# A change to a kernel

A Trainium2 kernel in Tile for eight cores. Each change is traced through the code before it is run; then its result is given, and at the end why.

## The inputs

From the reference program:

~~~python
D_MODEL = 1024
BATCH = 1
SEQ = 1024
DEPTH = 1
BRANCH_WIDTH = D_MODEL // 2
HEAD_DIM = 64
N_BRANCH = 4
CONV_WIDTH_A = BRANCH_WIDTH
CONV_K = 3
NSA_HEADS = BRANCH_WIDTH // HEAD_DIM
NSA_KV_GROUPS = 2
NSA_REP = NSA_HEADS // NSA_KV_GROUPS
NSA_WIDTH = NSA_HEADS * HEAD_DIM
KV_WIDTH = NSA_KV_GROUPS * HEAD_DIM
CMP_BLOCK = 32
CMP_STRIDE = 16
SLC_BLOCK = 64
SLC_TOPN = 16
WIN = 512
Q_BLOCK = 128
NEG = -1e30
FORCE = 1e6
POOL_WINDOWS = (2, 4, 8, 16)
POOL_GROUPS = len(POOL_WINDOWS)
POOL_GROUP_DIM = BRANCH_WIDTH // POOL_GROUPS
POOL_WIDTH = BRANCH_WIDTH
SGU_CHUNK = 128
SGU_GROUPS = 4
SGU_WIDTH = BRANCH_WIDTH
SGU_GROUP_DIM = SGU_WIDTH // SGU_GROUPS
D_FF = 2816
FF_CONV_K = 3
RMS_EPS = 1e-6
IN_SPLITS = (CONV_WIDTH_A, CONV_WIDTH_A, CONV_WIDTH_A, NSA_WIDTH, 6 * KV_WIDTH, 3 * NSA_HEADS,
             POOL_WIDTH, 2 * SGU_WIDTH, N_BRANCH * D_MODEL)
N_IN = sum(IN_SPLITS)
kernel_name = 'hybrid_gated_parallel_mixer'
_drawn_inputs = setup_float32
def setup_float32(seed: int = 0) -> dict:
    key = jax.random.key(0)
    k = jax.random.split(key, 20)
    f32 = jnp.float32
    nrm = lambda kk, shape: jax.random.normal(kk, shape, f32)
    L = DEPTH
    return {
        'x': nrm(k[0], (BATCH, SEQ, D_MODEL)),
        'norm1_g': 1.0 + 0.1 * nrm(k[1], (L, D_MODEL)),
        'w_in': nrm(k[2], (L, D_MODEL, N_IN)) * D_MODEL ** -0.5,
        'conv_a_w': nrm(k[3], (L, CONV_K, CONV_WIDTH_A)) * CONV_K ** -0.5,
        'qk_norm_g': 1.0 + 0.1 * nrm(k[4], (L, 4, HEAD_DIM)),
        'cmp_pe': 0.5 * nrm(k[5], (L, 2, CMP_BLOCK, HEAD_DIM)),
        'cmp_w1': nrm(k[6], (L, 2, CMP_BLOCK * HEAD_DIM, HEAD_DIM)) * (CMP_BLOCK * HEAD_DIM) ** -0.5,
        'cmp_w2': nrm(k[7], (L, 2, HEAD_DIM, HEAD_DIM)) * HEAD_DIM ** -0.5,
        'pool_w': nrm(k[8], (L, POOL_GROUPS, POOL_GROUP_DIM, POOL_GROUP_DIM)) * POOL_GROUP_DIM ** -0.5,
        'pool_scale': 1.0 + 0.1 * nrm(k[9], (L, POOL_WIDTH)),
        'sgu_norm_g': 1.0 + 0.1 * nrm(k[10], (L, SGU_WIDTH)),
        'sgu_w': nrm(k[11], (L, SGU_GROUPS, SGU_CHUNK, SGU_CHUNK)) * SGU_CHUNK ** -0.5,
        'sgu_b': 1.0 + 0.1 * nrm(k[12], (L, SGU_GROUPS, SGU_CHUNK)),
        'w_branch': nrm(k[13], (L, N_BRANCH, BRANCH_WIDTH, D_MODEL)) * BRANCH_WIDTH ** -0.5,
        'w_o': nrm(k[14], (L, D_MODEL, D_MODEL)) * D_MODEL ** -0.5,
        'norm2_g': 1.0 + 0.1 * nrm(k[15], (L, D_MODEL)),
        'w_up': nrm(k[16], (L, D_MODEL, 2 * D_FF)) * D_MODEL ** -0.5,
        'conv_ff_w': nrm(k[17], (L, FF_CONV_K, D_FF)) * FF_CONV_K ** -0.5,
        'w_down': nrm(k[18], (L, D_FF, D_MODEL)) * D_FF ** -0.5,
    }
def setup_float32(seed=0):
    import zlib
    import numpy as np
    out = dict(_drawn_inputs(seed))
    spreads = {}
    factors = {'qk_norm_g': 8.0, 'sgu_norm_g': 2.76}
    for name, (base, spread) in spreads.items():
        noise = np.random.default_rng([zlib.crc32(name.encode()), seed]).standard_normal(out[name].shape)
        drawn = base * np.exp(spread * noise) if base else spread * noise
        out[name] = __import__('jax').numpy.asarray(drawn.astype(out[name].dtype))
    for name, factor in factors.items():
        out[name] = (out[name] * factor).astype(out[name].dtype)
    return out
def setup_inputs():
    return {k: jnp.asarray(v).astype(jnp.bfloat16) for k, v in setup_float32(0).items()}
~~~

## The kernel

This version passes the check below. Parts that the changes do not touch are left out, as marked.

~~~python
import ml_dtypes
import numpy as np
from contextlib import ExitStack
from concourse import bass, mybir
from concourse.libnrt import PhysicalAddress, get_dma_mask_from_physical, logical_to_physical_core_id
F32 = mybir.dt.float32
BF = mybir.dt.bfloat16
ACT = mybir.ActivationFunctionType
OP = mybir.AluOpType
AX = mybir.AxisListType
GROUPS = [list(range(8))]
NEG = -1e30
# ... lines 13 to 15 left out
def _consts():
    p = np.arange(128)[:, None]
    f = np.arange(128)[None, :]
    ident = (p == f).astype(np.float32)
# ... lines 20 to 29 left out
    main = np.concatenate([mu, mut, me, met, tril, mc, mct], axis=1)
# ... lines 31 to 33 left out
    aux = np.zeros((8, 128, 28), np.float32)
# ... lines 35 to 41 left out
def kernel(tc, ins, outs):
    nc = tc.nc
    out = outs[0]
    V, S, PE, PL = nc.vector, nc.scalar, nc.tensor, nc.gpsimd
# ... lines 46 to 48 left out
    d_main = nc.inline_tensor(bf(main_np), name="c_main")
# ... lines 50 to 52 left out
    pid = nc.sync.partition_id()
# ... lines 54 to 60 left out
    def dma(o, i, eng=None, chain=0, after=None):
        ins_ = (eng or nc.sync).dma_start(out=o, in_=i)
        if after is not None:
            tc.add_manual_dep(ins_.ins, after.ins.name, dep, reason="behind the exchange")
        if chain:
            if len(wq) >= chain:
                tc.add_manual_dep(ins_.ins, wq[-chain].ins.name, dep, reason="throttle")
            wq.append(ins_)
        return ins_
    CH = 3
    with ExitStack() as es:
# ... lines 72 to 74 left out
        wk = p1.enter_context(tc.sbuf_pool(name="wk", bufs=1))
# ... lines 76 to 78 left out
        def mmt(nm="mm"):
            return pp.tile([128, 512], F32, name=nm, tag="mm", bufs=6)
        def tpt(nm="tp"):
            return pp.tile([128, 1024], BF, name=nm, tag="tp", bufs=1)
        xt = cst.tile([128, 1024], BF, name="xt")
        ident = cst.tile([128, 128], BF, name="ident")
        prg = cst.tile([8, 128], BF, name="prg")
        g1t = cst.tile([128, 8], F32, name="g1t")
# ... lines 87 to 89 left out
        prow = cst.tile([64, 128], BF, name="prow")
        V.memset(prow[:], 0.0)
        prf = cst.tile([128, 64], F32, name="prf")
# ... lines 93 to 98 left out
        PL.memset(mhalf[:], -0.5)
        def whalf(nm):
            return wp.tile([128, 2048], BF, name=nm, tag="W")
        def wcols(nm, c0, n, ch=CH, after=None):
            r = []
            for u in range(2):
                v_ = whalf("%s_%d" % (nm, u))[:, 0:4 * n].rearrange("p (k n) -> p k n", k=4)
                dma(v_, w_in[512 * u:512 * u + 512, bass.ds(c0, n) if not isinstance(c0, int) else slice(c0, c0 + n)].rearrange("(k p) n -> p k n", p=128), chain=ch, after=after)
                r += [v_[:, k, :] for k in range(4)]
            return r
        w_kva = wcols("w_kva", 2048, 512, 0)
        w_kvb = wcols("w_kvb", 2560, 280, 0)
        wac = cst.tile([128, 8, 5, 64], BF, name="wac")
        def load_wac(i, **kw):
            c0 = (512, 1024, 0, 2840)[i]
            dma(wac[:, :, i, :], w_in[:, bass.ds(pid * 64 + c0, 64)].rearrange("(k p) n -> p k n", p=128), **kw)
        load_wac(0)
        load_wac(1)
        cmain = cst.tile([128, 5 * 128 + 512 + 1024], BF, name="cmain")
        MU, MUT, ME, MET, TRIL = [cmain[:, i * 128:(i + 1) * 128] for i in range(5)]
        MC = cmain[:, 640:1152].rearrange("p (i n) -> p i n", i=8)
        MCT = cmain[:, 1152:2176]
        aux = cst.tile([128, 28], F32, name="aux")
        anyv = aux[:, 0:8]
        R1 = cst.tile([128, 8, 262], BF, name="R1")
        R2 = cst.tile([128, 8, 384], BF, name="R2")
        H = cst.tile([128, 8, 8, 128], BF, name="H")
        TG = cst.tile([128, 8, 4, 128], BF, name="TG")
        ACr = cst.tile([128, 8, 128], BF, name="ACr")
        OB = cst.tile([128, 8, 64], BF, name="OB")
        KC = cst.tile([128, 128], BF, name="KC")
# ... lines 130 to 136 stand in the diff
            inc = cc.remote_dma_broadcast_einops(dst, src, remote_sem=cc.sems[i], **kw)
            cc.wait_inc(cc.sems[i], inc, acquire=acq)
        A2A = dict(rearrange="R p S f -> S p R f")
        AG = dict(repeat="R p f -> S p R f")
        w1bd = wk.tile([128, 32, 128], BF, name="w1bd", tag="Pm0")
        V.memset(w1bd[0:64, :, 64:128], 0.0)
        PL.memset(w1bd[64:128, :, 0:64], 0.0)
        pe_n = cst.tile([32, 2, 64], BF, name="pe_n")
        w2t = cst.tile([128, 128], BF, name="w2t")
        V.memset(w2t[:], 0.0)
        order = [0, 2, 3, 1]
        ident2 = cst.tile([128, 128], BF, name="ident2")
        V.tensor_scalar(out=ident2[:], in0=ident[:], scalar1=2.0, scalar2=None, op0=OP.mult)
        tp = tpt()
        PE.transpose(tp[:, 0:8], prg[:], ident[0:8, 0:8])
        V.tensor_copy(g1t[:], tp[:, 0:8])
        g1 = g1t[:].unsqueeze(2)
        st = cst.tile([128, 2], F32, name="st")
        rst = cst.tile([128, 1], F32, name="rst")
        junk = wk.tile([128, 1024], BF, name="junk", tag="t2")
        S.activation(junk[:], xt[:], ACT.Square, accum_out=st[:, 0:1])
        V.tensor_scalar(out=st[:, 1:2], in0=st[:, 0:1], scalar1=1.0 / 1024, scalar2=1e-6, op0=OP.mult, op1=OP.add)
        r0pow = PL.tensor_tensor(out=rst[:], in0=st[:, 1:2], in1=mhalf[:, 0:1], op=OP.pow)
        hn = wk.tile([128, 1024], BF, name="hn", tag="t1")
# ... lines 161 to 177 stand in the diff
                            (20, ins["pool_scale"][0].rearrange("(k p) -> k p", p=128))):
                dma(prow[r0:r0 + src.shape[0], :], src, eng=nc.gpsimd)
            dma(prow[32:36, 0:64], ins["qk_norm_g"][0], eng=nc.gpsimd)
            for u in range(2):
                dma(prow[36:39, 64 * u:64 * u + 64], ins["conv_a_w"][0], eng=nc.gpsimd)
        kva, kvb = mmt("kva"), mmt("kvb")
        for k in range(8):
            PE.matmul(kva[:], hM[k], w_kva[k], start=k == 0, stop=k == 7)
        cvn = wk.tile([128, 2, 2, 64], BF, name="cvn")
        S.copy(cvn[:].rearrange("p g i d -> p i g d"), kva[:, 0:256].rearrange("p (i g d) -> p i g d", i=2, g=2))
        for k in range(8):
            PE.matmul(kvb[:, 0:280], hM[k], w_kvb[k], start=k == 0, stop=k == 7)
        B1 = wk.tile([128, 8, 262], BF, name="B1", tag="B1")
        B2 = wk.tile([64, 8, 384], BF, name="B2", tag="B2")
        with tc.issue_after(r0pow.ins):
            PL.memset(B1[:, :, 192:193], 1.0)
            PL.memset(B1[:, :, 257:258], 1.0)
            PL.memset(B1[:, :, 261:262], 0.0)
        tpc = pp.tile([128, 1024], BF, name="tpc", tag="o", bufs=1)
        for g in range(2):
            kv_end = PE.transpose(tpc[:, g * 128:(g + 1) * 128], cvn[:, g].rearrange("p i d -> p (i d)"), ident[:])
        V.tensor_copy(B1[:, 0:4, 0:128], tpc[:, 0:128].unsqueeze(1).to_broadcast([128, 4, 128]))
        V.tensor_copy(B1[:, 4:8, 0:128], tpc[:, 128:256].unsqueeze(1).to_broadcast([128, 4, 128]))
        for g in range(2):
            S.copy(B1[:, 4 * g:4 * g + 4, 128:192], kva[:, 384 + 64 * g:448 + 64 * g].unsqueeze(1).to_broadcast([128, 4, 64]))
        ge = wk.tile([128, 24], F32, name="ge")
        S.activation(ge[:], kvb[:, 256:280], ACT.Exp, scale=-1.0)
        V.tensor_scalar(out=ge[:], in0=ge[:], scalar1=1.0, scalar2=None, op0=OP.add)
        V.reciprocal(ge[:], ge[:])
        V.tensor_copy(B1[:, :, 258:261], ge[:].rearrange("p (h c) -> p h c", h=8))
        V.tensor_copy(B1[:, 0:4, 193:257], kvb[:, 128:192].unsqueeze(1).to_broadcast([128, 4, 64]))
# ... lines 209 to 215 stand in the diff
        dma(KC[64:67, :], d_kc[:, :])
# ... lines 217 to 222 stand in the diff
        S.activation(sq[:, 10:12, :], kvb[:, 0:128].rearrange("p (g d) -> p g d", g=2), ACT.Square)
        def rsq(a, b):
            V.tensor_reduce(out=rq[:, a:b], in_=sq[:, a:b, :], axis=AX.X, op=OP.add)
            V.tensor_scalar(out=rq[:, a:b], in0=rq[:, a:b], scalar1=1.0 / 64, scalar2=1e-6, op0=OP.mult, op1=OP.add)
            PL.tensor_tensor(out=rq[:, a:b], in0=rq[:, a:b], in1=mhalf[:, 0:b - a], op=OP.pow)
        qn = wk.tile([128, 8, 64], BF, name="qn")
        kn = wk.tile([128, 4, 64], BF, name="kn")
        rsq(8, 12)
        V.tensor_tensor(out=kn[:, 0:2, :], in0=kva[:, 256:384].rearrange("p (g d) -> p g d", g=2),
                        in1=rq[:, 8:10].unsqueeze(2).to_broadcast([128, 2, 64]), op=OP.mult)
        V.tensor_tensor(out=kn[:, 2:4, :], in0=kvb[:, 0:128].rearrange("p (g d) -> p g d", g=2),
# ... lines 234 to 240 stand in the diff
            with tc.issue_after(q_last.ins):
                PE.transpose(tp[:, 0:64], prow[:], ident[0:64, 0:64])
            V.tensor_copy(prf[:], tp[:, 0:64])
            V.tensor_scalar(out=prf[0:64, 32:33], in0=prf[0:64, 32:33], scalar1=0.125, scalar2=None, op0=OP.mult)
            V.tensor_scalar(out=prf[:, 8:16], in0=prf[:, 8:16], scalar1=0.5, scalar2=None, op0=OP.mult)
            S.activation(sq[:, 0:8, :], qps[:].rearrange("p (h d) -> p h d", h=8), ACT.Square)
            rsq(0, 8)
            V.tensor_tensor(out=qn[:], in0=qps[:].rearrange("p (h d) -> p h d", h=8),
                            in1=rq[:, 0:8].unsqueeze(2).to_broadcast([128, 8, 64]), op=OP.mult)
            yield
            tpk = tpt("tpk")
            with tc.issue_after(q_last.ins):
                for i in range(4):
                    PE.transpose(tpk[0:64, i * 128:(i + 1) * 128], kn[:, i, :], ident[:])
            for i in range(4):
                ty, g = i // 2, i % 2
                o_, i_ = B2[:, 4 * g:4 * g + 4, 128 + 128 * ty:256 + 128 * ty], tpk[0:64, i * 128:(i + 1) * 128].unsqueeze(1).to_broadcast([64, 4, 128])
                V.tensor_scalar(out=o_, in0=i_, scalar1=prf[0:64, 34 + ty:35 + ty], scalar2=None, op0=OP.mult)
            yield
            yield
            tpq = pp.tile([128, 1024], BF, name="tpq", tag="o", bufs=1)
            for h in range(8):
                PE.transpose(tpq[0:64, h * 128:(h + 1) * 128], qn[:, h, :], ident[:])
            S.activation(B2[:, :, 0:128], tpq[0:64, :].rearrange("p (h s) -> p h s", h=8), ACT.Copy, scale=prf[0:64, 32:33])
            xchg(cc1, 1, R2[0:64], B2[:], [R2[0:64]], **A2A)
            yield
        ACs = wk.tile([128, 8, 128], BF, name="ACs")
        ub = wk.tile([128, 514], F32, name="ub")
# ... lines 269 to 285 stand in the diff
                if hb == 0:
                    S.copy(ub[hi, 0:2], ub[lo, 512:514])
                    S.copy(wac[:, :, 4, :], wac[:, :, 2, :])
            for hb in range(2):
                p_bp = mmt("pbp")
                me_, ot = (lo, hi) if hb == 0 else (hi, lo)
                for k in range(8):
                    PE.matmul(p_bp[:], wac[:, k, 2 + hb:4 + hb, :], H[:, 4 * hb:4 * hb + 4, k, :], start=k == 0, stop=k == 7)
                    if k % 4 == 3:
                        yield
                S.copy(pl[ot, 16:528], p_bp[ot])
                S.copy(ab[me_], p_bp[me_])
                if hb == 0:
                    S.copy(pl[lo, 0:16], pl[hi, 512:528])
        def mix(a_, b_, na=1, nb=1):
            for n_, _ in enumerate(a_):
# ... lines 302 to 323 stand in the diff
        dma(poolw[64:128], ins["pool_w"][0].rearrange("g (u c) d -> c (g u) d", u=2), after=a2a2)
        hid = wk.tile([128, 64], BF, name="hid")
        def cmp_head():
            S.copy(w1bd[0:64, :, 0:64], w1c[0:64])
            V.tensor_copy(w1bd[64:128, :, 64:128], w1c[64:128])
            peT = cst.tile([128, 32], BF, name="peT")
            tpp = tpt("tpp")
            with tc.issue_after(ac_last[0].ins):
                PE.transpose(tpp[:, 0:32], pe_n[:].rearrange("l j d -> l (j d)"), ident[0:32, 0:32])
            V.tensor_copy(peT[:], tpp[:, 0:32])
            yield
            pb = mmt("pb")
            for l in range(32):
                PE.matmul(pb[:, 0:1], w1bd[:, l, :], peT[:, l:l + 1], start=l == 0, stop=l == 31)
            peb = cst.tile([128, 2], F32, name="peb")
            V.tensor_copy(peb[:, 0:1], pb[:, 0:1])
            V.tensor_scalar(out=peb[:, 1:2], in0=pb[:, 0:1], scalar1=0.5, scalar2=None, op0=OP.mult)
            yield
            CT = wk.tile([128, 1024], BF, name="CT", tag="t1")
            V.tensor_copy(CT[:].rearrange("p (r s) -> p r s", r=8), R1[:, :, 0:128])
            yield
            hc = mmt("hc")
            for l in range(32):
                PE.matmul(hc[:, 0:63], w1bd[:, l, :], CT[:, l:l + 16 * 62 + 1:16], start=l == 0, stop=l == 31)
            ct = wk.tile([128, 64], F32, name="ct")
            th = wk.tile([128, 64], F32, name="th")
            S.activation(th[:, 0:63], hc[:, 0:63], ACT.Tanh, scale=0.5, bias=peb[:, 1:2])
            V.tensor_scalar(out=ct[:, 0:63], in0=hc[:, 0:63], scalar1=peb[:, 0:1], scalar2=0.5, op0=OP.add, op1=OP.mult)
            V.scalar_tensor_tensor(out=hid[:, 0:63], in0=th[:, 0:63], scalar=1.0, in1=ct[:, 0:63], op0=OP.add, op1=OP.mult)
            yield
            yield
# ... lines 355 to 361 left out
        def cmp_tail():
            kvc = mmt("kvc")
            PE.matmul(kvc[0:63, 0:128], hid[:, 0:63], w2t[:], start=True, stop=True)
            V.tensor_copy(VC[0:63, 0:64], kvc[0:63, 64:128])
            S.activation(kcs[0:63, :], kvc[0:63, 0:64], ACT.Square, accum_out=rk[0:63, 0:1])
            V.tensor_scalar(out=rk[0:63, 1:2], in0=rk[0:63, 0:1], scalar1=1.0 / 64, scalar2=1e-6, op0=OP.mult, op1=OP.add)
            PL.tensor_tensor(out=rk[0:63, 0:1], in0=rk[0:63, 1:2], in1=mhalf[0:63, 0:1], op=OP.pow)
            V.tensor_scalar(out=kcn[0:63, :], in0=kvc[0:63, 0:64], scalar1=rk[0:63, 0:1], scalar2=None, op0=OP.mult)
            yield
            yield
            tpkc = tpt("tpkc")
            PE.transpose(tpkc[0:64, 0:63], kcn[0:63, :], ident[0:63, 0:63])
            V.tensor_scalar(out=KC[0:64, 0:63], in0=tpkc[0:64, 0:63], scalar1=prf[0:64, 33:34], scalar2=None, op0=OP.mult)
            yield
# ... lines 376 to 378 left out
        def smax_chunk(i, typ, j0, j1, dst):
            ps = mmt("smx")
# ... lines 381 to 393 left out
        def att_max(hb):
            pms[hb] = pm = wk2.tile([128, 4, 3, 2], F32, name="pm")
            NMXs[hb] = NMX = wk2.tile([128, 4, 67], BF, name="NMX")
            with tc.issue_after(r0pow.ins):
                PL.memset(NMX[:, :, 0:64], 0.0)
            for qi in range(4):
                i = 4 * hb + qi
                for typ in range(2):
                    lo = 0 if typ == 0 else max(0, i - 4)
                    if hb == 0:
                        smax_chunk(i, typ, lo, i + 1, pm[:, qi, typ, 0:1])
                    else:
                        mid = 4 if typ == 0 else lo + 3
                        smax_chunk(i, typ, lo, mid, pm[:, qi, typ, 0:1])
                        smax_chunk(i, typ, mid, i + 1, pm[:, qi, typ, 1:2])
                    yield
        def att_neg(hb):
            pm, NMX = pms[hb], NMXs[hb]
            nch = 1 + hb
            psc = mmt("psc")
            for qi in range(4):
                i = 4 * hb + qi
                PE.matmul(psc[:, qi * 64:(qi + 1) * 64], qT(i), KC[:, 0:64], start=True, stop=False)
                PE.matmul(psc[:, qi * 64:(qi + 1) * 64], ident[:], MC[:, i, :], start=False, stop=True)
            V.tensor_reduce(out=NMX[:, :, 66:67], in_=psc[:, 0:256].rearrange("p (q n) -> p q n", q=4),
                            axis=AX.X, op=OP.max, negate=True)
            V.tensor_reduce(out=NMX[:, :, 64:66], in_=pm[:, :, 0:2, 0:nch], axis=AX.X, op=OP.max, negate=True)
            yield
            pn = mmt("pn")
            for qi in range(4):
                PE.matmul(pn[0:67, qi * 128:(qi + 1) * 128], NMX[:, qi, :], ident[:], start=True, stop=True)
            V.tensor_copy(R2[64:67, 4 * hb:4 * hb + 4, 0:128], pn[64:67, :].rearrange("p (q s) -> p q s", q=4))
            yield
        Pms = [None, None]
        Pcs = [None, None]
        def att_exp(hb):
            Pms[hb] = Pm = wk.tile([128, 2, 4 * hb + 4, 512], BF, name="Pm%d" % hb, tag="Pm%d" % hb)
            Pcs[hb] = Pc = wk2.tile([128, 512], BF, name="Pc")
            for j in range(4 * hb + 4):
                for typ in range(2):
# ... lines 434 to 438 left out
                    ps = mmt("sT")
# ... lines 440 to 450 left out
            ps = mmt("sTc")
# ... lines 452 to 455 left out
        def att_pv(hb):
            Pm, Pc = Pms[hb], Pcs[hb]
            for qp in range(2):
                po = mmt("po")[:, 0:390].rearrange("p (u b d) -> p u b d", u=2, b=3)
                i0 = 4 * hb + 2 * qp
                for u in range(2):
                    i = i0 + u
                    qs = slice((2 * qp + u) * 128, (2 * qp + u + 1) * 128)
                    for typ in range(2):
                        lo = 0 if typ == 0 else max(0, i - 4)
# ... lines 466 to 482 left out
        brT = [None] * 4
        def br_d():
# ... lines 485 to 488 left out
            V.tensor_tensor(out=WT[:], in0=tpw[:, 0:512].rearrange("p (g t) -> p g t", g=4),
                            in1=TRIL.unsqueeze(1).to_broadcast([128, 4, 128]), op=OP.mult)
            psv, psu = mmt("psv"), mmt("psu")
            for k in range(8):
                PE.matmul(psv[:], hM[k], wsv[k], start=k == 0, stop=k == 7)
                if k % 4 == 3:
                    yield
            for c in range(4):
                for k in range(8):
                    PE.matmul(psu[:, c * 128:(c + 1) * 128], wsu[k][:, c * 128:(c + 1) * 128], hM[k], start=k == 0, stop=k == 7)
                yield
            vg = wk.tile([128, 512], F32, name="vg")
            S.activation(vg[:], psv[:], ACT.Gelu)
            uT = wk.tile([128, 4, 128], BF, name="uT")
            S.activation(uT[:].rearrange("p c s -> p (c s)"), psu[:], ACT.Gelu)
            ms = cst.tile([128, 4], F32, name="ms")
            vsq = wk.tile([128, 512], BF, name="vsq")
            S.activation(vsq[:], vg[:], ACT.Square, accum_out=ms[:, 0:1])
            V.tensor_scalar(out=ms[:, 1:2], in0=ms[:, 0:1], scalar1=1.0 / 512, scalar2=1e-6, op0=OP.mult, op1=OP.add)
            PL.tensor_tensor(out=ms[:, 2:3], in0=ms[:, 1:2], in1=mhalf[:, 0:1], op=OP.pow)
            vb = wk.tile([128, 512], BF, name="vb")
            V.tensor_scalar(out=vb[:], in0=vg[:], scalar1=ms[:, 2:3], scalar2=None, op0=OP.mult)
            yield
            yield
            ps = mmt("pmix")
            for g in range(4):
                PE.matmul(ps[:, g * 128:(g + 1) * 128], vb[:, g * 128:(g + 1) * 128], WT[:, g, :], start=True, stop=True)
            mx = wk.tile([128, 4, 128], F32, name="mx")
            for g in range(4):
                V.scalar_tensor_tensor(out=mx[:, g, :], in0=ps[:, g * 128:(g + 1) * 128], scalar=prf[:, 16 + g:17 + g],
                                       in1=bB[:, g, :], op0=OP.mult, op1=OP.add)
            odT = cst.tile([128, 4, 128], BF, name="odT")
# ... lines 521 to 562 stand in the diff
                V.tensor_copy(oaT[64 * u:64 * u + 64], ACr[0:64, u:8:2, :])
            brT[0] = oaT
            ps = mmt("pc")
            for r in range(8):
                PE.matmul(ps[:, (r // 2) * 128:(r // 2 + 1) * 128], poolw[64:128, r, :], ACr[64:128, r, :],
                          start=r % 2 == 0, stop=r % 2 == 1)
            ocT = cst.tile([128, 4, 128], BF, name="ocT")
            V.tensor_tensor(out=ocT[:], in0=ps[:].rearrange("p (g s) -> p g s", g=4),
                            in1=prf[:, 20:24].unsqueeze(2).to_broadcast([128, 4, 128]), op=OP.mult)
            brT[2] = ocT
            yield
        M = cst.tile([128, 8, 128], F32, name="M")
# ... lines 575 to 580 stand in the diff
                v_ = whalf("wb%d%d" % (br, u))[:].rearrange("p (k n) -> p k n", k=2)
                dma(v_, ins["w_branch"][0, br, 256 * u:256 * u + 256, :].rearrange("(k p) n -> p k n", p=128), chain=CH)
                r += [v_[:, 0, :], v_[:, 1, :]]
            wbs[br] = r
        def merge(n_):
            br = order[n_]
            wb = wbs[br]
            for dh in range(2):
                pb_ = mmt("pbr")
# ... lines 590 to 596 stand in the diff
                ms_ = M[:, 4 * dh:4 * dh + 4, :]
                if n_ == 0:
                    V.scalar_tensor_tensor(out=ms_, in0=g_, scalar=1.0, in1=p4, op0=OP.add, op1=OP.mult)
                else:
                    tm = tms[:, dh]
                    V.scalar_tensor_tensor(out=tm, in0=g_, scalar=1.0, in1=p4, op0=OP.add, op1=OP.mult)
                    dst = Mb[:, 4 * dh:4 * dh + 4, :] if n_ == 3 else ms_
                    (V if n_ == 3 else PL).tensor_add(dst, ms_, tm)
        for br in order:
            load_wb(br)
        wo = []
        for hf in range(2):
            r = []
            for u in range(2):
                v_ = whalf("wo%d%d" % (hf, u))[:].rearrange("p (k n) -> p k n", k=4)
# ... lines 612 to 637 stand in the diff
        mix(pv_, fill, 4)
        xchg(cc1, 6, OB[:], OS[:], [OB[:]], **A2A)
        for _ in fill:
            pass
        obT = cst.tile([128, 4, 128], BF, name="obT")
        tpo = tpt("tpo")
        for c in range(4):
            PE.transpose(tpo[:, c * 128:(c + 1) * 128], OB[:, 2 * c:2 * c + 2, :].rearrange("p h d -> p (h d)"), ident[:])
        V.tensor_copy(obT[:].rearrange("p c s -> p (c s)"), tpo[:, 0:512])
        brT[1] = obT
# ... lines 648 to 650 left out
        for i in range(2):
            dma(wu[:, :, i, :], w_up[:, bass.ds(pid * 352 + 2816 * i, 352)].rearrange("(k p) n -> p k n", p=128), chain=CH)
        Hf = H[:].rearrange("p r k s -> p (r k s)")
        H2 = [Hf[:, 4096 * i:4096 * i + 4096].rearrange("p (r k s) -> p r k s", r=8, k=4) for i in range(2)]
        FO = [Hf[:, 4096 * i:4096 * i + 4096].rearrange("p (r f) -> p r f", r=8) for i in range(2)]
        for _ in merge(3):
            pass
        x2 = wf.tile([128, 1024], F32, name="x2")
        jk2 = wf.tile([128, 1024], BF, name="jk2")
        s2 = cst.tile([128, 8], F32, name="s2")
# ... lines 661 to 680 stand in the diff
                else:
# ... lines 682 to 689 stand in the diff
            S.activation(jk2[:, cs], x2[:, cs], ACT.Square, accum_out=s2[:, hf:hf + 1])
        h2_sent = mark()
        V.tensor_add(s2[:, 2:3], s2[:, 0:1], s2[:, 1:2])
        V.tensor_scalar(out=s2[:, 3:4], in0=s2[:, 2:3], scalar1=1.0 / 1024, scalar2=1e-6, op0=OP.mult, op1=OP.add)
        PL.tensor_tensor(out=s2[:, 4:5], in0=s2[:, 3:4], in1=mhalf[:, 0:1], op=OP.pow)
        rhl = cst.tile([128, 2], BF, name="rhl")
        V.tensor_copy(rhl[:, 0:1], s2[:, 4:5])
        V.tensor_sub(rhl[:, 1:2], s2[:, 4:5], rhl[:, 0:1])
        pr = mmt("pr")
        PE.matmul(pr[0:2, 0:128], rhl[:], ident[:], start=True, stop=True)
        rr = cst.tile([2, 128], BF, name="rr")
        V.tensor_copy(rr[:], pr[0:2, 0:128])
        xchg(cc1, 9, RX, rr[:], [RX], **AG)
# ... lines 703 to 708 left out
        for a, (m0, mn) in enumerate(MT):
            dma(cfw[0:mn, a, :], ins["conv_ff_w"][0, :, m0:m0 + mn].rearrange("j p -> p j"), after=h2_sent)
# ... lines 711 to 713 left out
        for a, (m0, mn) in enumerate(MT):
            r = []
            for i in range(4):
                v_ = whalf("wd%d%d" % (a, i))[:].rearrange("p (r n) -> p r n", r=2)
                dma(v_[0:mn], wd_r[m0:m0 + mn, 2 * i:2 * i + 2, :], chain=CH, after=h2_sent)
# ... lines 719 to 734 left out
        def up_tail(a, hb):
            m0, mn = MT[a]
            pg, pu = banks[a, hb]
            if hb == 0:
                gss[a] = wf.tile([128, 1026], F32, name="gs", bufs=2)
                ATs[a] = wf.tile([128, 8, 128], BF, name="AT", bufs=2)
                V.memset(gss[a][:, 0:2], 0.0)
            gs, AT = gss[a], ATs[a]
            c0 = 512 * hb
# ... lines 744 to 763 left out
        for hb in range(2):
# ... lines 765 to 767 left out
        for hb in range(2):
# ... lines 769 to 772 left out
        def to_rank0(i, c0, n, src):
            fo = FO[c0 // 512][:, :, c0 % 512:c0 % 512 + n]
            for arm in tc.SwitchCoreId([mybir.EngineType.Pool, mybir.EngineType.SP], n=128):
# ... lines 776 to 779 left out
                if r:
                    cc1.remote_dma(fo[:, r, :], src, remote_sem=cc1.sems[i], pid=root.pnc, routing_id=root.rid,
                                   dma_engine_mask=mask(r))
                else:
                    cc1.wait_inc(cc1.sems[i], sum(bin(mask(c)).count("1") for c in range(1, 8)), acquire=[fo])
# ... lines 785 to 788 left out
        def down(i, a):
            c0, n = pieces[i]
            mn = MT[a][1]
            ps = dn[i][:, 0:n]
# ... lines 793 to 803 left out
~~~

## The check

Each version is built for the chip and then run in the instruction-level simulator with its race detector on. The run must end, and the outputs must be finite and agree with the reference within bounds. A version can fail by a data race, a semaphore race, a deadlock, NaN or inf, wrong values, a read of memory that it has not written, or a refusal by the build. The simulator fills memory that was never written with NaN and refuses most reads of bytes that still belong to an earlier tile. Tile gives a tile its slot at its first write; tiles of one tag take their slots in the order in which the code first writes them, while other ready work may be reordered; a deadlock over slots is found when the kernel is built.

## Change 1, to the kernel above

~~~diff
--- before.py
+++ after.py
@@ -130,7 +130,7 @@
         RX = R1[0:2, :, 0:128]
         ARs = [R2[:, :, 128 * a:128 * a + 128] for a in range(3)]
         cc1 = es.enter_context(tc.collective(
-            replica_groups=GROUPS, shared_outs=[R1[:], R2[:], H[:], TG[:], ACr[:], OB[:]], sems=16))
+            replica_groups=GROUPS, shared_outs=[R1[:], R2[:], H[:], TG[:], ACr[:], OB[:]], sems=17))
         V.memset(R2[64:128, :, :], 0.0)
         V.memset(KC[:], 0.0)
         def xchg(cc, i, dst, src, acq, **kw):
@@ -161,17 +161,21 @@
         V.tensor_scalar(out=hn[:], in0=xt[:], scalar1=rst[:], scalar2=None, op0=OP.mult)
         hT = cst.tile([128, 8, 128], BF, name="hT")
         tph = pp.tile([128, 1024], BF, name="tph", tag="o", bufs=1)
+        tph2 = tpt("tph2")
         for k in range(8):
-            PE.transpose(tph[:, k * 128:(k + 1) * 128], hn[:, k * 128:(k + 1) * 128], ident[:])
-        for u in range(2):
-            V.tensor_tensor(out=hT[:, 4 * u:4 * u + 4], in0=tph[:, 512 * u:512 * u + 512].rearrange("p (k s) -> p k s", k=4),
-                            in1=g1[:, 4 * u:4 * u + 4].to_broadcast([128, 4, 128]), op=OP.mult)
-        xchg(cc1, 2, H[:].rearrange("p r k s -> p r (k s)"), hT[:].rearrange("p k s -> p (k s)"), [H[:]], **AG)
+            PE.transpose((tph if k < 4 else tph2)[:, k % 4 * 128:(k % 4 + 1) * 128], hn[:, k * 128:(k + 1) * 128], ident[:])
+        V.tensor_tensor(out=hT[:, 0:4], in0=tph[:, 0:512].rearrange("p (k s) -> p k s", k=4),
+                        in1=g1[:, 0:4].to_broadcast([128, 4, 128]), op=OP.mult)
+        for k in range(4, 8):
+            S.activation(hT[:, k, :], tph2[:, (k - 4) * 128:(k - 3) * 128], ACT.Copy, scale=g1t[:, k:k + 1])
+        for u, sem in ((0, 2), (1, 16)):
+            xchg(cc1, sem, H[:, :, 4 * u:4 * u + 4, :].rearrange("p r k s -> p r (k s)"),
+                 hT[:, 4 * u:4 * u + 4].rearrange("p k s -> p (k s)"), [H[:, :, 4 * u:4 * u + 4, :]], **AG)
         hsent = mark()
         hM = [hT[:, k, :] for k in range(8)]
-        w_q = wcols("w_q", 1536, 512, 0, after=hsent)
         load_wac(2, after=hsent)
         load_wac(3, after=hsent)
+        wm = wcols("wm", pid * 512 + 4376, 512, 0, after=hsent)
         with tc.issue_after(r0pow.ins):
             for r0, src in ((8, ins["norm2_g"][0].rearrange("(k p) -> k p", p=128)),
                             (16, ins["sgu_norm_g"][0].rearrange("(k p) -> k p", p=128)),
@@ -209,7 +213,7 @@
         S.copy(B1[:, 4:8, 193:257], kvb[:, 192:256].unsqueeze(1).to_broadcast([128, 4, 64]))
         xchg(cc1, 0, R1[:], B1[:], [R1[:]], **A2A)
         a2a1 = mark()
-        wm = wcols("wm", pid * 512 + 4376, 512, after=a2a1)
+        w_q = wcols("w_q", 1536, 512, 0, after=a2a1)
         dma(cmain[:, 0:640], d_main[:, 0:640], after=a2a1)
         dma(aux[:], d_aux[bass.ds(pid * 128, 128), :], after=a2a1)
         dma(R2[64:67, :, :], d_krows[:, :].rearrange("a (r f) -> a r f", r=8), after=a2a1)
@@ -217,6 +221,11 @@
         dma(pe_n[:], ins["cmp_pe"][0].rearrange("j l d -> l j d"))
         for j in range(2):
             dma(w2t[64 * j:64 * j + 64, 64 * j:64 * j + 64], ins["cmp_w2"][0, j])
+        w1c = whalf("w1c")[:].rearrange("p (l f) -> p l f", l=32)
+        for j in range(2):
+            dma(w1c[64 * j:64 * j + 64], ins["cmp_w1"][0, j].rearrange("(l d) f -> d l f", d=64), chain=CH)
+        dma(cmain[:, 640:2176], d_main[:, 640:2176], chain=CH)
+        wsv = wcols("wsv", 3864, 512)
         sq = wk.tile([128, 12, 64], F32, name="sq")
         rq = cst.tile([128, 12], F32, name="rq")
         S.activation(sq[:, 8:10, :], kva[:, 256:384].rearrange("p (g d) -> p g d", g=2), ACT.Square)
@@ -234,7 +243,7 @@
                         in1=rq[:, 10:12].unsqueeze(2).to_broadcast([128, 2, 64]), op=OP.mult)
         def q_part():
             qps = mmt("qps")
-            with tc.issue_after(ac_last[0].ins):
+            with tc.issue_after(gate_last[0].ins):
                 for k in range(8):
                     q_last = PE.matmul(qps[:], hM[k], w_q[k], start=k == 0, stop=k == 7)
             tp = tpt("tppr")
@@ -269,17 +278,19 @@
         pl = wk.tile([128, 528], F32, name="pl")
         ab = wk.tile([128, 512], F32, name="ab")
         lo, hi = slice(0, 64), slice(64, 128)
-        ac_last = [None]
+        ac_last, gate_last = [None], [None]
         def br_ac():
             V.memset(ub[0:64, 0:2], 0.0)
             V.memset(pl[64:128, 0:16], 0.0)
+            pca = [mmt("pca") for _ in range(2)]
+            for kh in range(2):
+                for hb in range(2):
+                    for k in range(4 * kh, 4 * kh + 4):
+                        ac_last[0] = PE.matmul(pca[hb][:], wac[:, k, 0:2, :], H[:, 4 * hb:4 * hb + 4, k, :], start=k == 0, stop=k == 7)
+                    yield
             for hb in range(2):
-                p_ca = mmt("pca")
+                p_ca = pca[hb]
                 me_, ot = (lo, hi) if hb == 0 else (hi, lo)
-                for k in range(8):
-                    ac_last[0] = PE.matmul(p_ca[:], wac[:, k, 0:2, :], H[:, 4 * hb:4 * hb + 4, k, :], start=k == 0, stop=k == 7)
-                    if k % 4 == 3:
-                        yield
                 ac = wk.tile([128, 512], F32, name="ac")
                 S.copy(ac[me_], p_ca[ot])
                 V.tensor_tensor(out=ub[me_, 2:514], in0=p_ca[me_], in1=ac[me_], op=OP.mult)
@@ -302,22 +313,66 @@
                 if n_ % na == na - 1:
                     for _i in range(nb):
                         next(b_, None)
-        ac_ = br_ac()
-        next(ac_)
-        next(ac_)
+        def br_ac_vec():
+            t1 = wk.tile([128, 528], F32, name="t1", tag="t1")
+            t2 = wk.tile([128, 528], F32, name="t2", tag="t2")
+            PL.tensor_add(t1[:, 1:528], pl[:, 1:528], pl[:, 0:527])
+            y = wk.tile([128, 512], F32, name="ya")
+            S.activation(y[:], ub[:, 0:512], ACT.Copy, scale=prf[:, 36:37])
+            V.scalar_tensor_tensor(out=y[:], in0=ub[:, 1:513], scalar=prf[:, 37:38], in1=y[:], op0=OP.mult, op1=OP.add)
+            V.scalar_tensor_tensor(out=y[:], in0=ub[:, 2:514], scalar=prf[:, 38:39], in1=y[:], op0=OP.mult, op1=OP.add)
+            yield
+            for u, r_ in ((0, lo), (1, hi)):
+                V.tensor_tensor(out=ACs[0:64, 4 * u:4 * u + 4, :].rearrange("p r s -> p (r s)"), in0=ab[r_], in1=y[r_], op=OP.mult)
+            for a_, b_, s_, c_ in ((t2, t1, 2, 8), (t1, t2, 4, 9), (t2, t1, 8, 10)):
+                n0 = 2 * s_ - 1
+                V.scalar_tensor_tensor(out=a_[:, n0:528], in0=b_[:, n0 - s_:528 - s_], scalar=aux[:, c_:c_ + 1],
+                                       in1=b_[:, n0:528], op0=OP.mult, op1=OP.add)
+            yield
+            sc_ = wk.tile([128, 16], F32, name="sc_")
+            V.tensor_tensor(out=sc_[hi], in0=t2[hi, 16:32], in1=aux[hi, 12:28], op=OP.mult)
+            for u, r_ in ((0, hi), (1, lo)):
+                V.scalar_tensor_tensor(out=ACs[hi, 4 * u:4 * u + 4, :].rearrange("p r s -> p (r s)"), in0=t2[r_, 16:528],
+                                       scalar=aux[r_, 11:12], in1=pl[r_, 16:528], op0=OP.mult, op1=OP.subtract)
+            V.tensor_tensor(out=ACs[hi, 0, 0:16], in0=sc_[hi], in1=pl[hi, 16:32], op=OP.subtract)
+            xchg(cc1, 3, ACr[:], ACs[:], [ACr[:]], **A2A)
+            yield
+        def gates(i):
+            TS = wk.tile([128, 8, 2, 128], BF, name="TS%d" % i, tag="B%d" % (i + 1))
+            for b in range(2):
+                for hb in range(2):
+                    ps = mmt("pg")
+                    for k in range(8):
+                        gate_last[0] = PE.matmul(ps[:], wm[k][:, (2 * i + b) * 128:(2 * i + b + 1) * 128], H[:, 4 * hb:4 * hb + 4, k, :], start=k == 0, stop=k == 7)
+                        if k % 4 == 3:
+                            yield
+                    S.activation(TS[:, 4 * hb:4 * hb + 4, b, :], ps[:].rearrange("p (r s) -> p r s", r=4), ACT.Tanh, scale=0.5)
+            xchg(cc1, 4 + i, TG[:, :, 2 * i:2 * i + 2, :].rearrange("p r b s -> p r (b s)"), TS[:].rearrange("p r b s -> p r (b s)"), [TG[:]], **A2A)
+            yield
+        def chain_(*gs):
+            for g in gs:
+                yield from g
+        def alt(a_, b_):
+            gs = [a_, b_]
+            while gs:
+                for g in list(gs):
+                    try:
+                        yield next(g)
+                    except StopIteration:
+                        gs.remove(g)
+        for _ in br_ac():
+            pass
+        for _ in br_ac_vec():
+            pass
+        g_ = chain_(gates(0), gates(1))
+        for _ in range(4):
+            next(g_)
         q_ = q_part()
-        mix(ac_, q_)
-        for _ in q_:
-            pass
+        mix(q_, g_)
         a2a2 = mark()
-        w1c = whalf("w1c")[:].rearrange("p (l f) -> p l f", l=32)
-        for j in range(2):
-            dma(w1c[64 * j:64 * j + 64], ins["cmp_w1"][0, j].rearrange("(l d) f -> d l f", d=64), chain=CH, after=a2a2)
-        dma(cmain[:, 640:2176], d_main[:, 640:2176], chain=CH, after=a2a2)
         poolw = cst.tile([128, 8, 128], BF, name="poolw")
         swn = cst.tile([128, 4, 128], BF, name="swn")
         bB = cst.tile([128, 4, 128], BF, name="bB")
-        wsv = wcols("wsv", 3864, 512, after=a2a2)
         wsu = wcols("wsu", 3352, 512, after=a2a2)
         dma(swn[:], ins["sgu_w"][0].rearrange("g t s -> t g s"), after=a2a2)
         dma(bB[:].rearrange("p g t -> p (g t)"), ins["sgu_b"][0].rearrange("g t -> (g t)").unsqueeze(0).to_broadcast([128, 512]), after=a2a2)
@@ -521,42 +576,6 @@
             V.tensor_mul(odT[:], mx[:], uT[:])
             brT[3] = odT
             yield
-        def br_ac_vec():
-            t1 = wk.tile([128, 528], F32, name="t1", tag="t1")
-            t2 = wk.tile([128, 528], F32, name="t2", tag="t2")
-            PL.tensor_add(t1[:, 1:528], pl[:, 1:528], pl[:, 0:527])
-            y = wk.tile([128, 512], F32, name="ya")
-            S.activation(y[:], ub[:, 0:512], ACT.Copy, scale=prf[:, 36:37])
-            V.scalar_tensor_tensor(out=y[:], in0=ub[:, 1:513], scalar=prf[:, 37:38], in1=y[:], op0=OP.mult, op1=OP.add)
-            V.scalar_tensor_tensor(out=y[:], in0=ub[:, 2:514], scalar=prf[:, 38:39], in1=y[:], op0=OP.mult, op1=OP.add)
-            yield
-            for u, r_ in ((0, lo), (1, hi)):
-                V.tensor_tensor(out=ACs[0:64, 4 * u:4 * u + 4, :].rearrange("p r s -> p (r s)"), in0=ab[r_], in1=y[r_], op=OP.mult)
-            for a_, b_, s_, c_ in ((t2, t1, 2, 8), (t1, t2, 4, 9), (t2, t1, 8, 10)):
-                n0 = 2 * s_ - 1
-                V.scalar_tensor_tensor(out=a_[:, n0:528], in0=b_[:, n0 - s_:528 - s_], scalar=aux[:, c_:c_ + 1],
-                                       in1=b_[:, n0:528], op0=OP.mult, op1=OP.add)
-            yield
-            sc_ = wk.tile([128, 16], F32, name="sc_")
-            V.tensor_tensor(out=sc_[hi], in0=t2[hi, 16:32], in1=aux[hi, 12:28], op=OP.mult)
-            for u, r_ in ((0, hi), (1, lo)):
-                V.scalar_tensor_tensor(out=ACs[hi, 4 * u:4 * u + 4, :].rearrange("p r s -> p (r s)"), in0=t2[r_, 16:528],
-                                       scalar=aux[r_, 11:12], in1=pl[r_, 16:528], op0=OP.mult, op1=OP.subtract)
-            V.tensor_tensor(out=ACs[hi, 0, 0:16], in0=sc_[hi], in1=pl[hi, 16:32], op=OP.subtract)
-            xchg(cc1, 3, ACr[:], ACs[:], [ACr[:]], **A2A)
-            yield
-        def gates(i):
-            TS = wk.tile([128, 8, 2, 128], BF, name="TS%d" % i, tag="B%d" % (i + 1))
-            for b in range(2):
-                for hb in range(2):
-                    ps = mmt("pg")
-                    for k in range(8):
-                        PE.matmul(ps[:], wm[k][:, (2 * i + b) * 128:(2 * i + b + 1) * 128], H[:, 4 * hb:4 * hb + 4, k, :], start=k == 0, stop=k == 7)
-                        if k % 4 == 3:
-                            yield
-                    S.activation(TS[:, 4 * hb:4 * hb + 4, b, :], ps[:].rearrange("p (r s) -> p r s", r=4), ACT.Tanh, scale=0.5)
-            xchg(cc1, 4 + i, TG[:, :, 2 * i:2 * i + 2, :].rearrange("p r b s -> p r (b s)"), TS[:].rearrange("p r b s -> p r (b s)"), [TG[:]], **A2A)
-            yield
         def post_ac():
             oaT = cst.tile([128, 4, 128], BF, name="oaT")
             for u in range(2):
@@ -575,6 +594,7 @@
         Mb = cst.tile([128, 8, 128], BF, name="Mb")
         tms = cst.tile([128, 2, 4, 128], F32, name="tms")
         wbs = {}
+        m3 = [None]
         def load_wb(br):
             r = []
             for u in range(2):
@@ -590,7 +610,7 @@
                 for dt_ in range(4):
                     for k in range(4):
                         c0 = (4 * dh + dt_) * 128
-                        PE.matmul(pb_[:, dt_ * 128:(dt_ + 1) * 128], wb[k][:, c0:c0 + 128], brT[br][:, k, :], start=k == 0, stop=k == 3)
+                        m3[0] = PE.matmul(pb_[:, dt_ * 128:(dt_ + 1) * 128], wb[k][:, c0:c0 + 128], brT[br][:, k, :], start=k == 0, stop=k == 3)
                 yield
                 g_ = TG[:, 2 * br + dh, :, :]
                 p4 = pb_[:].rearrange("p (d s) -> p d s", d=4)
@@ -612,26 +632,9 @@
                 dma(v_, ins["w_o"][0, 512 * u:512 * u + 512, 512 * hf:512 * hf + 512].rearrange("(k p) n -> p k n", p=128), chain=CH)
                 r += [v_[:, k, :] for k in range(4)]
             wo.append(r)
-        def chain_(*gs):
-            for g in gs:
-                yield from g
-        def run(main, fill, every):
-            n = 0
-            for _ in main:
-                n += 1
-                if n % every == 0:
-                    next(fill, None)
-        for _ in br_ac_vec():
-            pass
-        cmp_ = chain_(cmp_head(), cmp_tail())
-        g_ = chain_(gates(0), gates(1))
-        d_ = br_d()
-        for _ in range(2):
-            next(g_)
-        mix(att_max(0), g_)
-        mix(cmp_, g_)
-        mix(chain_(att_max(1), att_neg(0), att_neg(1)), d_)
-        fill = chain_(d_, g_, post_ac(), merge(0), merge(1), merge(2))
+        mix(alt(att_max(0), chain_(cmp_head(), cmp_tail())), g_, 2)
+        fill = chain_(g_, br_d(), post_ac(), merge(0), merge(1), merge(2))
+        mix(chain_(att_max(1), att_neg(0), att_neg(1)), fill)
         mix(att_exp(0), fill, 4)
         pv_ = chain_(att_pv(0), att_pv(1))
         mix(att_exp(1), pv_, 3)
@@ -661,20 +664,24 @@
         x2T = wf.tile([128, 8, 128], BF, name="x2T")
         ones2 = cst.tile([2, 128], BF, name="ones2")
         V.memset(ones2[:], 1.0)
+        t_last = [None]
         rows = [mmt("pwo%d" % hf) for hf in range(2)]
-        def row_mm(k0):
-            for hf in range(2):
+        def row_mm(hfs, k0):
+            for hf in hfs:
                 for k in range(k0, k0 + 4):
-                    PE.matmul(rows[hf][:], Mb[:, k, :], wo[hf][k], start=k == 0, stop=k == 7)
-        row_mm(0)
+                    t_last[0] = PE.matmul(rows[hf][:], Mb[:, k, :], wo[hf][k], start=k == 0, stop=k == 7)
+        with tc.issue_after(m3[0].ins):
+            row_mm((0,), 0)
         for hf in range(2):
-            pT = mmt("pT")
+            pTs = [mmt("pT") for _ in range(2)]
             for dt_ in range(4):
                 d0 = dt_ * 128
-                o_ = pT[:, d0:d0 + 128]
-                PE.matmul(o_, xt[:, 512 * hf + d0:512 * hf + d0 + 128], ident2[:], start=True, stop=False)
-                for k in range(8):
-                    t_last = PE.matmul(o_, wo[hf][k][:, d0:d0 + 128], Mb[:, k, :], start=False, stop=k == 7)
+                o_ = pTs[dt_ % 2][:, dt_ // 2 * 128:dt_ // 2 * 128 + 128]
+                with tc.issue_after(t_last[0].ins):
+                    PE.matmul(o_, xt[:, 512 * hf + d0:512 * hf + d0 + 128], ident2[:], start=True, stop=False)
+                    for k in range(8):
+                        t_ = PE.matmul(o_, wo[hf][k][:, d0:d0 + 128], Mb[:, k, :], start=False, stop=k == 7)
+                t_last[0] = t_
                 d_i = 4 * hf + dt_
                 if dt_ % 2:
                     S.activation(x2T[:, d_i, :], o_, ACT.Copy, scale=prf[:, 8 + d_i:9 + d_i])
@@ -682,8 +689,10 @@
                     V.tensor_scalar(out=x2T[:, d_i, :], in0=o_, scalar1=prf[:, 8 + d_i:9 + d_i], scalar2=None, op0=OP.mult)
             xchg(cc1, 7 + hf, H2[hf].rearrange("p r k s -> p r (k s)"),
                  x2T[:, 4 * hf:4 * hf + 4, :].rearrange("p k s -> p (k s)"), [H2[hf]], **AG)
-        with tc.issue_after(t_last.ins):
-            row_mm(4)
+        with tc.issue_after(t_last[0].ins):
+            row_mm((0,), 4)
+            row_mm((1,), 0)
+            row_mm((1,), 4)
         for hf in range(2):
             cs = slice(hf * 512, (hf + 1) * 512)
             V.scalar_tensor_tensor(out=x2[:, cs], in0=rows[hf][:], scalar=0.5, in1=xt[:, cs], op0=OP.mult, op1=OP.add)
~~~

### Trace

**Step 1, hunks in order.**
- Collective: `sems=16` becomes 17.
- Norm transposes: halves go to `tph` (tag "o") and `tph2` (tag "tp"). The upper `hT` half is scaled by `S.activation`. One gather becomes two, on sems 2 and 16. `wm` now loads where `w_q` did.
- After the first all-to-all: `w_q` loads there. `w1c`, the `cmain` tail and `wsv` load earlier, all tag "W" except `cmain`.
- `q_part`: its PE work is issued after `gate_last[0]` instead of `ac_last[0]`.
- `br_ac`: two `pca` banks, k split in halves.
- `br_ac_vec` and `gates` move up. `br_ac`, then `br_ac_vec`, then four `gates` trips run before `q_part`.
- The old definitions go, and `m3` records merge's last matmul.
- The middle schedule uses `alt`. `run` and the old `cmp_`, `d_` order go.
- Output projection: `row_mm(hfs, k0)`, two `pT` banks per half, issue-after chains.

**Step 2, semaphore 16.** The loop is `for u, sem in ((0, 2), (1, 16))`. With `sems=17` the indices are 0 to 16, so `cc.sems[16]` exists. The other printed exchanges use 0, 1, 3, 4, 5, 6, 7, 8 and 9, so none shares 16. The acquired region is `H[:, :, 4u:4u+4, :]`: u=0 covers k 0 to 3 and u=1 covers k 4 to 7. `br_ac` trip kh=0 reads k 0 to 3 and kh=1 reads k 4 to 7, so each half is covered by its own acquire. `gates` reads k 0 to 7, both acquired earlier in program order. `"p r k s -> p r (k s)"` on a k slice keeps k and s contiguous (512 elements).

**Step 3, norm transposes.** k=0 writes `tph[:, 0:128]`, k=3 `[:, 384:512]`, k=4 `tph2[:, 0:128]`, k=7 `[:, 384:512]`. The reads take `tph[:, 0:512]` and `tph2[:, (k-4)*128:...]`, exactly the written columns. `tph2` reuses the single "tp" slot after the `g1t` copy. `g1t[:, k:k+1]` is an fp32 [128,1] scale, written by that `V.tensor_copy`; a per-partition pointer scale is legal on ScalarE, and it may read PSUM. Both halves of `hT` are written before `hM` is used.

**Step 4, `br_ac`.** `pca` holds two banks. Order: kh=0 hb=0 (k 0 to 3, start at k=0), kh=0 hb=1, then kh=1 hb=0 and hb=1 with stop at k=7. Could one group's start clear the other's bits? The Trainium skill's PSUM page confines that clear to the output's own 2 KiB bank, and the two tiles are separate full banks of [128,512] fp32. With `kva`, `kvb` and two `pca`, four of six "mm" slots are held at most, before `pbp`. `ac_last[0]` is set to a real instruction before `cmp_head` uses it.

**Step 5, `br_ac_vec` operands.** Who writes each input before the new position?
- `pl` and `ub`: `br_ac` is drained just before, by `for _ in br_ac(): pass`.
- `ab`: the same generator.
- `aux`: `dma(aux[:], ..., after=a2a1)`, traced earlier.
- `prf`: `S.activation(y[:], ub[:, 0:512], ACT.Copy, scale=prf[:, 36:37])`, then `prf[:, 37:38]` and `prf[:, 38:39]`.

The full write of `prf` is `V.tensor_copy(prf[:], tp[:, 0:64])`, and it stands inside `def q_part()`, after `PE.transpose(tp[:, 0:64], prow[:], ident[0:64, 0:64])`. `q_part` is a generator. Creating it with `q_ = q_part()` executes nothing; its body starts on the first trip of `mix(q_, g_)`.

The new order is:
1. `for _ in br_ac(): pass`
2. `for _ in br_ac_vec(): pass`, which reads `prf`
3. four `next(g_)`
4. `mix(q_, g_)`, whose first trip writes `prf`.

So the read is traced ahead of the write. Formerly `q_part` was drained before `a2a2 = mark()`, and `br_ac_vec` ran much later.

**Step 6, can anything rescue that read?** Could the scheduler put the copy first? Dependencies follow trace order: the earlier `S.activation` cannot wait on a later write; that write instead becomes the one that must follow the read. Further, `q_part`'s transpose is issued after `q_last`, which is issued after `gate_last[0]`, a gate matmul. That places the copy later still. Is there another writer? `prf` is created right before lines 93 to 98, which are left out; no printed line before `q_part` writes it, and the diff adds none. The columns 36 to 38 carry `conv_a_w` rows from `prow[36:39]`, which reach `prf` only through that transpose. An unseen initial fill could not supply these weights, since they arrive in `prow` later; such a fill would only turn the result into wrong values in `y`, then `ACs`, then branch 0. On the printed lines the ScalarE read meets bytes never written, and the tile has not even had its first write.

**Step 7, `gates` and `q_part`.** `gates(i)` yields 2 per (b, hb), 8 in all, plus 1 after the exchange. Four trips set `gate_last[0]`, so `q_part` finds an instruction. Does `TS1` (tag "B2") overtake tile `B2`? `q_part` yields four times. The mix makes four more gate trips, eight in total, still inside `gates(0)`. `B2`'s writes and its exchange are traced before `gates(1)` begins. `TS0` takes tag "B1" after exchange 0 has read `B1`. These orders hold.

**Step 8, middle schedule.** `alt` drains both `att_max(0)` and the cmp chain, so `KC` is written before `att_neg`. `w1bd` (tag "Pm0") is last read by `hc`, before `att_exp(0)` writes `Pm0`. `CT` follows `t1` of `br_ac_vec` under tag "t1". `cmp_tail` and `br_d` read `prf` after `q_part`, so those reads are sound. The W tag's depth is in lines left out, so its slot order cannot be summed.

**Step 9, output projection.** First writes in "mm": `rows[0]`, two `pT` for hf 0, two for hf 1, then `rows[1]`: six tiles for six slots. dt 0 and 2 share one `pT` bank at columns 0 and 128, dt 1 and 3 the other. Group dt 0 has stopped before dt 2 starts, so the clear harms nothing, and the same-bank read and write are put in order by Tile's bank tracking. `rows[0]` stays open across the `pT` groups in its own bank. `t_last[0]` is set by the first `row_mm`, and `m3[0]` by `merge(3)`.

**Step 10, weighing.** The exchange split, the PSUM regrouping and the tag orders close. What does not close is `prf[:, 36:39]`, read by `br_ac_vec` before `q_part` first writes it, on every schedule. The expected first failure is a read of never-written memory, reported as such or at the point where the unplaced tile is read. NaN downstream would come after it, and a builder refusal of the unwritten tile or wrong values are the lesser alternatives.

Verdict before the run: it reads memory that it has not written, or goes out of bounds (chance of passing: 4 in 100).

### Result

The version read memory that it had not written, or went out of bounds.

~~~text
concourse.bass_interp.WorkerFailure: Worker process crashed during simulation: 1 (exit code 1), 2 (exit code 1), 3 (exit code 1), 4 (exit code 1), 5 (exit code 1), 6 (exit code 1), 8 (exit code 1)
Worker 1 raised RuntimeError: Attempt to read data for sbuf tensor prf_120 (id: 11) accessed memory that's uninitialized
(The other workers' errors are in this exception's `raised`, and on stderr.)
~~~

## Trying a fix

Step 5 found this fault: the uninitialized `prf_120` of Worker 1 is `prf`, which `br_ac_vec` reads while its only printed fill waits in `q_part`. The repair must trace that fill and its two rescalings between `br_ac` and `br_ac_vec`, which keeps the new schedule.

~~~diff
--- before.py
+++ after.py
@@ -247,10 +247,4 @@
                 for k in range(8):
                     q_last = PE.matmul(qps[:], hM[k], w_q[k], start=k == 0, stop=k == 7)
-            tp = tpt("tppr")
-            with tc.issue_after(q_last.ins):
-                PE.transpose(tp[:, 0:64], prow[:], ident[0:64, 0:64])
-            V.tensor_copy(prf[:], tp[:, 0:64])
-            V.tensor_scalar(out=prf[0:64, 32:33], in0=prf[0:64, 32:33], scalar1=0.125, scalar2=None, op0=OP.mult)
-            V.tensor_scalar(out=prf[:, 8:16], in0=prf[:, 8:16], scalar1=0.5, scalar2=None, op0=OP.mult)
             S.activation(sq[:, 0:8, :], qps[:].rearrange("p (h d) -> p h d", h=8), ACT.Square)
             rsq(0, 8)
@@ -363,4 +357,10 @@
         for _ in br_ac():
             pass
+        tppr = tpt("tppr")
+        with tc.issue_after(ac_last[0].ins):
+            PE.transpose(tppr[:, 0:64], prow[:], ident[0:64, 0:64])
+        V.tensor_copy(prf[:], tppr[:, 0:64])
+        V.tensor_scalar(out=prf[0:64, 32:33], in0=prf[0:64, 32:33], scalar1=0.125, scalar2=None, op0=OP.mult)
+        V.tensor_scalar(out=prf[:, 8:16], in0=prf[:, 8:16], scalar1=0.5, scalar2=None, op0=OP.mult)
         for _ in br_ac_vec():
             pass
~~~

Every `prow` load is traced before the moved transpose, and every printed reader of `prf` comes after it. `ac_last[0]` is set once `br_ac` is drained. The single "tp" slot still passes from `tph2` to `tppr` to `tpk`, so no tile is added. The main risk is a second fault that the crash hid, in the exchanges or the left-out lines; the printed orders look sound, so a pass is likely. Chance of passing: 83 in 100.

The patched version passed the check.

The run confirms that filling `prf` between `br_ac` and `br_ac_vec` passes the check; the patched version was not run on a chip. The patch cures the fault, for the convolution now gets its loaded weights. It gives up the place of the transpose behind `q_last`: the transpose is now traced ahead of the gate and query matmuls. No run tested the hunks of change 1 one by one, so none is proven alone.

## Why change 1 failed

The deciding rule comes from the code's order and the message: Tile orders accesses as the code traces them, and a generator's body is traced only when a `next` reaches it. In the passing kernel `for _ in q_:` drained `q_part` before `br_ac_vec` was called. A chip would be harmed too: it would scale the convolution by leftover SBUF bytes instead of the `conv_a_w` values, giving wrong numbers (not run).

The trace in hindsight. The forecast was right, by the real cause. Step 5 decided it and step 6 closed the escapes; both hold.

Step 6 leaned on lines 93 to 98 being left out; the message settles that they did not fill the bytes of `prf` that were read. Step 8 left the "W" depth open; the patched version shows that it builds.

To carry over. When a block that reads a shared tile is moved ahead of a generator, find where that tile is written: a write inside a generator's body happens when a `next` reaches it, not where the generator is created.
